# Transformer block: differential and sparse attention heads, gated MLP, final norm

A Trainium2 kernel in raw Bass, and a series of changes to it. Each change is traced through the code, then its result is given.

SP streams weight chunks into the three `raw` slots; ACT copies each into `w_hi`, and GpSimd subtracts to get `w_lo`, so that PE multiplies split pairs into PSUM. Attention runs as a static list of 100 slots, and a planner on the host spreads the pieces of the projection jobs over 105 steps between them. PE computes scores, transposes and products, ACT the exponentials and copies, DVE the bias sums and evacuations. Counting semaphores such as `s_split`, `s_job`, `s_evac`, `s_exp` and `s_w1` order the engines. `blk` and `w1` share the space of `xres`, so `x` is loaded a second time after the compression jobs.

## The inputs

The reference program's inputs, by name, type and shape:

~~~text
x: float32 [1, 512, 1024]
norm1: float32 [1, 1024]
w_in: float32 [1, 1024, 2840]
lambda_q1: float32 [1, 64]
lambda_k1: float32 [1, 64]
lambda_q2: float32 [1, 64]
lambda_k2: float32 [1, 64]
diff_subln: float32 [1, 128]
cmp_pos_k: float32 [1, 32, 64]
cmp_w1_k: float32 [1, 2048, 256]
cmp_w2_k: float32 [1, 256, 64]
cmp_pos_v: float32 [1, 32, 64]
cmp_w1_v: float32 [1, 2048, 256]
cmp_w2_v: float32 [1, 256, 64]
nsa_norm: float32 [1, 512]
w_out: float32 [1, 1024, 1024]
norm2: float32 [1, 1024]
w_gate: float32 [1, 1024, 2816]
w_up: float32 [1, 1024, 2816]
w_down: float32 [1, 2816, 1024]
rel_bias: float32 [32, 12]
final_norm: float32 [1024]
~~~

## The kernel

This version passes the check below. Parts that the changes do not touch are left out, as marked.

~~~python
import math
from contextlib import ExitStack
import numpy as np
import concourse.bass as bass
from concourse import mybir
F32 = mybir.dt.float32
F32R = mybir.dt.float32r
ALU = mybir.AluOpType
ACT = mybir.ActivationFunctionType
AX = mybir.AxisListType
P = 128
D = 1024
T = 512
NT = T // P
KT = D // P
DIFF_HEADS, HD = 4, 64
NSA_HEADS, GROUPS = 8, 2
HEADS_PER_GROUP = NSA_HEADS // GROUPS
NHEADS = DIFF_HEADS + NSA_HEADS
N_BUCKETS, MAX_DISTANCE = 32, 128
CMP_LEN, CMP_STRIDE, CMP_HIDDEN = 32, 16, 256
N_CMP = (T - CMP_LEN) // CMP_STRIDE + 1
NC = 32
D_FF = 2816
FT = D_FF // P
EPS = 1e-6
NEG = 1e30
SCALE = HD ** -0.5
LAMBDA_INIT = 0.8 - 0.6 * math.exp(0.0)
COL = {"dq": 0, "dk": 512, "dv": 1024, "nq": 1536, "kc": 2048, "vc": 2176, "ksl": 2304, "vsl": 2432,
       "kw": 2560, "vw": 2688, "gt": 2816}
GATES = 24
WARM = 12
WARM_GAP = (5, 3, 5)
RAW_SLOTS = 3
SPLIT_SLOTS = 4
W1_SLOTS = 4
E_SLOTS = 4
BIAS_SLOTS = 3
LEAD_JOBS = 1
AHEAD = {"q": 4, "k": 4, "dq": 4, "dk": 6, "dv": -2, "hc": 4}
V_COLS = 2 * P + GATES
SLOT = 4 * V_COLS
def shape_constants():
    ident = np.eye(P, dtype=np.float32)
    dist = 255 - np.arange(384)
    half = N_BUCKETS // 2
    pos = np.maximum(dist, 1).astype(np.float32)
    far = half + (np.log(pos / half) / math.log(MAX_DISTANCE / half) * (N_BUCKETS - half)).astype(np.int32)
    bucket = np.where(dist < half, np.maximum(dist, 0), np.minimum(far, N_BUCKETS - 1))
    choice = np.zeros((N_BUCKETS, 384), np.float32)
    for j in range(384):
        if dist[j] >= 0:
            choice[bucket[j], j] -= 1.0
            choice[N_BUCKETS - 1, j] += 1.0
    causal = np.broadcast_to(np.where(dist < 0, np.float32(NEG), np.float32(0)), (NHEADS, 384))
    q = np.arange(T)[:, None]
    n = np.arange(NC)[None, :]
    hidden = (n * CMP_STRIDE + CMP_LEN - 1 > q) | (n >= N_CMP)
    cmask = np.where(hidden, np.float32(NEG), np.float32(0)).reshape(NT, P, NC).transpose(1, 0, 2)
    has = (np.arange(T) >= CMP_LEN - 1).astype(np.float32).reshape(NT, P).T
    return {"c_ident": ident, "c_choice": choice, "c_causal": np.ascontiguousarray(causal),
            "c_cmask": np.ascontiguousarray(cmask), "c_has": np.ascontiguousarray(has)}
PROJ_JOBS = [("q", 0), ("k", "ksl"), ("vg", 0), ("vg", 1), ("k", "kw"), ("q", 1),
             ("dq", 0), ("dk", 0), ("dv", (0, 0)), ("dv", (0, 1)), ("c", 0), ("c", 1), ("q", 2), ("dq", 1), ("h", 0), ("dk", 1),
             ("h", 1), ("q", 3), ("ht", 0), ("dq", 2), ("hc", 0), ("dk", 2), ("dv", (1, 0)), ("dv", (1, 1)), ("dk", 3),
             ("mt", 4), ("dq", 3), ("mt", 5), ("mt", 6)]
OUT_JOBS = [("mt", 7)] + [("og", (z // 4, z % 4)) for z in range(8)]
OUT_JOBS += [("mt", z) for z in range(4)]
LAST_JOBS = OUT_JOBS[-6:]
OUT_JOBS += [("od", (dh, t)) for dh in range(2) for t in range(NT)]
BASE_JOBS = 4
BEGIN = [(0, 0), (0, 1), (0, 2), (1, 0), (1, 1), (1, 2)] + [(j, kt) for kt in range(3, 8) for j in range(2)]
PIECES = {"ht": 1, "hc": 1, "mt": 1, "og": 4, "od": 4}
PIECE_US = {"h": 0.86, "ht": 0.45, "hc": 0.9, "mt": 0.45, "dv": 0.73}
ACT_UNITS = {"q": 2, "dq": 2, "k": 2, "dk": 2, "mt": 1}
DVE_UNITS = {"q": 2, "dq": 2, "k": 2, "dk": 2, "c": 2}
def plan_chunks():
    chunks = [j for j in PROJ_JOBS if j[0] not in ("h", "ht", "hc", "mt")]
    chunks += [("o", (dh, kc)) for kc2 in (2, 0) for dh in range(2) for kc in (kc2, kc2 + 1)]
    fill = len(chunks)
    for f in range(FT):
        chunks += [("gate", f), ("up", f)]
    chunks += [("down", (dh, kc)) for dh in range(2) for kc in range(FT // 2)]
    return chunks, fill
def plan_slots():
    slots = []
    groups = [(h, b) for h in range(2, NSA_HEADS) for b in range(2)]
    pairs = [(h, i) for h in range(DIFF_HEADS) for i in range(NT)]
    def nsa(h, b):
        slots.extend(("nsa", h, b, i) for i in range(NT))
    def diff(n):
        slots.extend(("diff", pairs[n][0], m, pairs[n][1]) for m in range(2))
    for b in range(2):
        nsa(0, b), nsa(1, b)
    for n in range(10):
        nsa(*groups[n])
        if n in (8, 9):
            slots.append(("cmp", 0, 0, 2 * (n - 8)))
        diff(n)
        if n in (8, 9):
            slots.append(("cmp", 0, 0, 2 * (n - 8) + 1))
    nsa(*groups[10]), nsa(*groups[11])
    for n in range(10, 4 * DIFF_HEADS):
        diff(n)
    return slots
def slot_us(slot):
    kind, _, b, i = slot
    if kind == "cmp":
        return 2.9
    us = (0.23, 0.24, 0.35, 0.46)[i]
    return us if kind == "diff" and b == 0 else us + 0.336 * (i + 1)
def hymba_block(nc, x, norm1, w_in, lambda_q1, lambda_k1, lambda_q2, lambda_k2, diff_subln,
                cmp_pos_k, cmp_w1_k, cmp_w2_k, cmp_pos_v, cmp_w1_v, cmp_w2_v, nsa_norm,
                w_out, norm2, w_gate, w_up, w_down, rel_bias, final_norm,
                c_ident, c_choice, c_causal, c_cmask, c_has, bias_scratch, bias_rows, out):
    chunks, n_fill = plan_chunks()
    jobs = PROJ_JOBS + OUT_JOBS
    slots = plan_slots()
    n_slots, n_jobs = len(slots), len(jobs)
    index = {c: k for k, c in enumerate(chunks)}
    job_of = {c: j for j, c in enumerate(jobs)}
    def late(c):
        return index[c] - n_fill + 1
    def chunks_of(j):
        kind, a = jobs[j]
        if kind == "vg":
            return index[("vg", 0)], index[("vg", 1)]
        if kind == "dv":
            return index[("dv", (a[0], 0))], index[("dv", (a[0], 1))]
        if kind in ("og", "od"):
            kc = 2 if kind == "og" else 0
            return index[("o", (a[0], kc))], index[("o", (a[0], kc + 1))]
        return index[jobs[j]], index[jobs[j]]
    free_job = {}
    for j in range(n_jobs):
        if jobs[j][0] not in ("h", "ht", "hc", "mt"):
            for k in chunks_of(j):
                free_job[k] = j
    frees = [[k for k in range(n_fill) if free_job[k] == j] for j in range(n_jobs)]
    def wanted(slot):
        kind, h, b, _ = slot
        if kind == "cmp":
            need = [("hc", 0)]
        elif kind == "nsa":
            need = [("q", h // 2), ("k", "kw" if b else "ksl")]
        else:
            need = [("dq", h), ("dk", h), ("dv", (h // 2, 1))]
        return [(job_of[x_], AHEAD[x_[0]]) for x_ in need]
    def needed(slot, kinds):
        return max([j + 1 for j, _ in wanted(slot) if jobs[j][0] in kinds] + [BASE_JOBS])
    last_diff_qk = {h: max(i for i, x_ in enumerate(slots) if x_[:2] == ("diff", h)) for h in range(DIFF_HEADS)}
    cmp_slot = [i for i, x_ in enumerate(slots) if x_[0] == "cmp"]
    cmp_last = cmp_slot[-1]
    last_nsa = max(i for i, x_ in enumerate(slots) if x_[0] == "nsa")
    late_head = min(x_[1] for x_ in slots[cmp_last:] if x_[0] == "nsa")
    assert all(x_[1] < late_head for x_ in slots[:cmp_slot[0]] if x_[0] == "nsa")
    n_steps = n_slots + 5
    pieces = [(j, p) for j in range(BASE_JOBS, n_jobs) for p in range(PIECES.get(jobs[j][0], 8))]
    at = pieces.index((job_of[("mt", 7)], 0))
    pieces[at:at + 4] = pieces[at + 1:at + 4] + pieces[at:at + 1]
    n_plan = sum(1 for j, _ in pieces if jobs[j] not in LAST_JOBS and jobs[j][0] != "od")
    first_slot = {("mt", 4): cmp_last + 6, ("mt", 7): last_nsa + 6}
    first_slot.update({(z, h): last_diff_qk[h - 2] - 1 for z in ("dq", "dk") for h in (2, 3)})
    def ready(j):
        return 1 + (ACT_UNITS.get(jobs[j][0], 0) > 1) + DVE_UNITS.get(jobs[j][0], 1)
    def after(j):
        kind, a = jobs[j]
        return [j - 2] + {"h": [job_of.get(("c", a))], "ht": [job_of[("h", 1)]], "hc": [job_of[("ht", 0)]]}.get(kind, [])
    ended = {j: -1 - ready(j) for j in range(BASE_JOBS)}
    piece_upto, done, lag = [], 0, 0.0
    while jobs[pieces[done][0]] != jobs[BASE_JOBS + LEAD_JOBS]:
        ended[pieces[done][0]] = -1
        done += 1
    lead = done
    own = [slot_us(x_) for x_ in slots] + [1.0] * 5
    cost = [PIECE_US.get(jobs[j][0], 0.69) for j, _ in pieces]
    due = [(s - ahead, 1 + max(n for n, (z, _) in enumerate(pieces) if z == j)) for s in range(n_slots)
           for j, ahead in wanted(slots[s]) if j >= BASE_JOBS]
    due.append((n_steps - 1, n_plan))
    for s in range(n_steps):
        rate = max((sum(cost[done:upto]) + sum(own[s:d + 1])) / (d + 1 - s) for d, upto in due if d >= s and (d < n_slots or s > last_nsa))
        lag = min(lag + rate - own[s], 4.0)
        if s - ended.get(job_of[("h", 1)], -9) in (3, 4):
            lag += 1.3
        must = max([upto for d, upto in due if d <= s] + [0])
        while done < n_plan:
            j, p = pieces[done]
            if s < first_slot.get(jobs[j], 0) or (done >= must and lag < cost[done] / 2):
                break
            if p == 0 and any(ended[z] + ready(z) - (z == j - 2) > s for z in after(j)):
                break
            if (j, p) == (job_of[("og", (0, 0))], 3) and ended[j - 1] + ready(j - 1) > s:
                break
            lag -= cost[done]
            done += 1
            ended[j] = s
        piece_upto.append(done)
    plan_to = pieces[done][0]
    rest = [j for j in range(plan_to, n_jobs) if jobs[j][0] != "od"]
    act_units, dve_units = ([[] for _ in range(n_steps + 6)] for _ in range(2))
    frees_in = [[] for _ in range(n_steps + 6)]
    at_act = at_dve = 0
    for j in range(BASE_JOBS, plan_to):
        frees_in[ended[j] + 1].append(j)
        n_act = ACT_UNITS.get(jobs[j][0], 0)
        for u in range(n_act):
            at_act = max(at_act, ended[j] + 1 + u)
            act_units[at_act].append((j, u))
        for u in range(DVE_UNITS.get(jobs[j][0], 1)):
            at_dve = max(at_dve, ended[j] + 1 + u + (n_act > 1))
            dve_units[at_dve].append((j, u))
    turned = [s for s in range(n_slots) if not (slots[s][0] == "diff" and slots[s][2] == 0)]
    turn = {s: n for n, s in enumerate(turned)}
    of_upto = [sum(1 for x_ in turned[:n + 1] if slots[x_][0] != "diff") for n in range(len(turned))]
    od_upto = [n + 1 - of_upto[n] for n in range(len(turned))]
    turns_upto = [sum(1 for x_ in turned if x_ <= s) for s in range(n_slots)]
    def bias_head(slot):
        return slot[1] if slot[0] == "diff" else DIFF_HEADS + slot[1]
    bias_order = []
    for s in slots:
        if s[0] != "cmp" and bias_head(s) not in bias_order:
            bias_order.append(bias_head(s))
    bias_first = {h: min(i for i, s in enumerate(slots) if s[0] != "cmp" and bias_head(s) == h) for h in bias_order}
    bias_last = {h: max(i for i, s in enumerate(slots) if s[0] != "cmp" and bias_head(s) == h) for h in bias_order}
    his = {"q": 2, "dq": 2, "k": 4, "dk": 2}
    mt_order = [a for kind, a in jobs if kind == "mt"]
    hi_before = [sum(his.get(jobs[i][0], 0) for i in range(j)) for j in range(n_jobs)]
    with ExitStack() as ctx:
        def sem(name):
            return ctx.enter_context(nc.semaphore(name))
        def sb(name, shape, dt=F32, stack=ctx):
            return stack.enter_context(nc.sbuf_tensor(name, shape, dt))
        ps = [ctx.enter_context(nc.psum_tensor(f"bank{b}", [P, 512], F32)) for b in range(8)]
        PROJ, SCORE, TURN, OUTP = ps[0:2], ps[2:4], ps[4:6], ps[6:8]
        GATE, UP = ps[6:8], ps[0:2]
        FOUR = [[ps[6], ps[7], ps[0], ps[1]], [ps[2], ps[3], ps[4], ps[5]]]
        ident = sb("ident", [P, P])
        cols = sb("cols", [P, 56])
        relb = sb("relb", [N_BUCKETS, NHEADS])
        cmask = sb("cmask", [P, NT, NC])
        has_cmp = sb("has_cmp", [P, NT])
        lam = sb("lam", [P, 8])
        w2 = sb("w2", [P, 2, 2, HD])
        stat = sb("stat", [P, 64])
        gates = sb("gates", [P, NT, GATES])
        ones = sb("ones", [P, P])
        nmax = sb("nmax", [P, 8])
        ssum = sb("ssum", [P, n_slots])
        dsum = sb("dsum", [P, DIFF_HEADS * NT])
        coef = sb("coef", [P, n_slots])
        cstat = sb("cstat", [P, NT, 4, NSA_HEADS])
        sq = sb("sq", [P, 512])
        eps = sb("eps", [P, 1])
        with ExitStack() as compress:
            blk = [sb(f"blk{i}", [P, 16, GROUPS, NC], F32, compress) for i in range(2)]
            w1 = sb("w1", [P, W1_SLOTS, 2 * CMP_HIDDEN], F32, compress)
        xres = sb("xres", [P, NT, D])
        xT_hi = sb("xT_hi", [P, KT, T], F32R)
        xT_lo = sb("xT_lo", [P, KT, T], F32R)
        raw = sb("raw", [P, RAW_SLOTS, SLOT])
        w_hi = sb("w_hi", [P, SPLIT_SLOTS, SLOT], F32R)
        w_lo = sb("w_lo", [P, SPLIT_SLOTS, SLOT], F32R)
        with ExitStack() as attention:
# ... lines 265 to 272 left out
            E = sb("E", [P, E_SLOTS, 512], F32, attention)
            PT = sb("PT", [P, 2, 512], F32, attention)
# ... lines 275 to 296 left out
        s_final_g = sem("s_final_g")
        s_raw = [sem(f"s_raw{i}") for i in range(RAW_SLOTS)]
        s_bias = [sem(f"s_bias{i}") for i in range(BIAS_SLOTS)]
        s_scratch, s_dup = sem("s_scratch"), [sem(f"s_dup{h}") for h in range(DIFF_HEADS)]
        s_spread = [sem(f"s_spread{i}") for i in range(3)]
        s_whi, s_split = sem("s_whi"), sem("s_split")
        s_job, s_chunk = sem("s_job"), sem("s_chunk")
        s_w1raw = [sem(f"s_w1raw{i}") for i in range(W1_SLOTS)]
        s_w1 = sem("s_w1")
        s_cols_t, s_cols = sem("s_cols_t"), sem("s_cols")
# ... lines 307 to 325 left out
        N_ROWS = 53
        def wv_hi(k):
            return w_hi[:, k % SPLIT_SLOTS, :]
        def wv_lo(k):
            return w_lo[:, k % SPLIT_SLOTS, :]
        def mix_hi(kt):
            return mixT[:, 2 * ((kt + 4) % KT), :]
        def mix_lo(kt):
            return mixT[:, 2 * ((kt + 4) % KT) + 1, :]
        def chunk_src(k):
            kind, a = chunks[k]
            if kind in ("o", "down"):
                w = w_out if kind == "o" else w_down
# ... lines 339 to 344 left out
            elif kind == "k":
                w, c0 = w_in, COL[a]
            elif kind == "dv":
                pair, half = a
                c0 = COL["dv"] + 2 * P * pair
                return w_in[0].rearrange("(k p) n -> p k n", p=P)[:, 4 * half:4 * half + 4, c0:c0 + 2 * P]
            elif kind == "q":
# ... lines 352 to 355 left out
        def chunk_cols(k):
            return SLOT if chunks[k][0] == "vg" else 1024
        turned_x = [(kt, (ps[2], ps[3], ps[4], ps[5], ps[2], ps[3], ps[4], ps[5])[kt]) for kt in range(KT)]
        block = ctx.enter_context(nc.Block())
        @block.sync
        def _(sp):
            def load_w1(first, last):
                for n in range(first, last):
                    kv, p = n // 8, n % 8
                    was = n - W1_SLOTS
                    if was < 0:
                        sp.wait_ge(s_norm, NT)
                    elif was % 8 == 7:
                        sp.wait_ge(s_job, job_of[("h", was // 8)] + 1)
                    else:
                        sp.wait_ge(s_w1, 7 * (was // 8) + was % 8 + 1)
                    src = (cmp_w1_k, cmp_w1_v)[kv][0].rearrange("(j p) n -> p j n", p=P)[:, 2 * p:2 * p + 2, :]
                    sp.dma_start(w1[:, n % W1_SLOTS, :].rearrange("p (k n) -> p k n", k=2), src).then_inc(s_w1raw[n % W1_SLOTS], 16)
            for t in range(NT):
                sp.dma_start(xres[:, t, :], x[0, t * P:(t + 1) * P, :]).then_inc(s_x[t], 16)
            def spread_bias(n):
                h = bias_order[n]
                if n >= 3:
                    sp.wait_ge(s_spread[n % 3], 16 * (n // 3))
                sp.dma_start(bias_rows[h, :, :], bias_scratch[h:h + 1, :].to_broadcast([P, 384])).then_inc(s_spread[n % 3], 16)
            for k in range(len(chunks)):
                if k == RAW_SLOTS:
                    for n, v in enumerate((lambda_q1, lambda_k1, lambda_q2, lambda_k2)):
                        sp.dma_start(lam_in[:, n, :], v[0].partition_broadcast(P)).then_inc(s_lamin, 16)
                    for n, v in enumerate((cmp_w2_k, cmp_w2_v)):
                        sp.dma_start(w2[:, n, :, :], v[0].rearrange("(m p) d -> p m d", p=P)).then_inc(s_small, 16)
                    sp.dma_start(cmask[:, :, :], c_cmask).then_inc(s_small, 16)
                    sp.dma_start(has_cmp[:, :], c_has).then_inc(s_small, 16)
                    sp.wait_ge(s_bvec, 1)
                    sp.dma_start(bias_scratch[:, :], bias_vec[:, :]).then_inc(s_scratch, 16)
                    sp.wait_ge(s_scratch, 16)
                    for n in range(3):
                        spread_bias(n)
                if k >= RAW_SLOTS:
                    sp.wait_ge(s_split, k - RAW_SLOTS + 1)
                dst = raw[:, k % RAW_SLOTS, :]
                signal = s_raw[k % RAW_SLOTS]
                if chunks[k][0] == "vg":
                    half = chunks[k][1]
                    w = w_in[0].rearrange("(k p) n -> p k n", p=P)[:, 4 * half:4 * half + 4, :]
                    dst = dst.rearrange("p (k n) -> p k n", k=4)
                    sp.dma_start(dst[:, :, 0:P], w[:, :, COL["vsl"]:COL["vsl"] + P]).then_inc(signal, 16)
                    sp.dma_start(dst[:, :, P:V_COLS], w[:, :, COL["vw"]:COL["gt"] + GATES]).then_inc(signal, 16)
                else:
                    src = chunk_src(k)
                    sp.dma_start(dst[:, 0:1024].rearrange("p (k n) -> p k n", k=src.shape[1]), src).then_inc(signal, 16)
                if 8 <= k < 8 + NHEADS - 3:
                    spread_bias(k - 5)
                if chunks[k] == ("c", 1):
                    load_w1(0, W1_SLOTS)
                if chunks[k] == ("dk", 2):
                    load_w1(W1_SLOTS, 12)
                if chunks[k] == ("dv", (1, 0)):
                    load_w1(12, 16)
                if chunks[k] == ("dv", (1, 1)):
                    sp.wait_ge(s_job, job_of[("h", 1)] + 1)
                    for t in range(NT):
                        sp.dma_start(xres[:, t, :], x[0, t * P:(t + 1) * P, :]).then_inc(s_x[t], 16)
            for t in range(NT):
                if t == NT - 1:
                    sp.wait_ge(s_ya, 1)
                sp.wait_ge(s_y, t + 1)
                sp.dma_start(out[0, t * P:(t + 1) * P, :], xres[:, t, :]).then_inc(s_out, 16)
            sp.wait_ge(s_out, 16 * NT)
        def raw_landed(eng, k):
            loads = sum(2 if chunks[m][0] == "vg" else 1 for m in range(k % RAW_SLOTS, k + 1, RAW_SLOTS))
            eng.wait_ge(s_raw[k % RAW_SLOTS], 16 * loads)
        @block.gpsimd
        def _(pool):
            pool.dma_start(ident[:, :], c_ident).then_inc(s_ident, 16)
            pool.dma_start(rows[0:8, :], norm1[0].rearrange("(k p) -> k p", p=P)).then_inc(s_rows, 16)
            pool.dma_start(rows[8:16, :], norm2[0].rearrange("(k p) -> k p", p=P)).then_inc(s_rows, 16)
            pool.dma_start(rows[16:17, :], diff_subln).then_inc(s_rows, 16)
            pool.dma_start(rows[17:21, :], nsa_norm[0].rearrange("(k p) -> k p", p=P)).then_inc(s_rows, 16)
            pool.dma_start(rows[21:37, :], cmp_pos_k[0].rearrange("(j l) d -> j (l d)", l=2)).then_inc(s_rows, 16)
            pool.dma_start(rows[37:53, :], cmp_pos_v[0].rearrange("(j l) d -> j (l d)", l=2)).then_inc(s_rows, 16)
            def split(k):
                n = chunk_cols(k)
                pool.wait_ge(s_whi, k + 1)
                nc.gpsimd.tensor_tensor(wv_lo(k)[:, 0:n], raw[:, k % RAW_SLOTS, 0:n],
                                        wv_hi(k)[:, 0:n].bitcast(F32), ALU.subtract).then_inc(s_split, 1)
            def double_keys(j):
                pool.wait_ge(s_evac, j + 1)
                for hd in range(2):
                    here, there = slice(hd * HD, (hd + 1) * HD), slice((1 - hd) * HD, (2 - hd) * HD)
                    for z in range(2):
                        k_ = k_diff[:, jobs[j][1] % 2, z, hd, :]
                        pool.dma_start(k_[there, :], k_[here, :]).then_inc(s_dup[jobs[j][1]], 16)
            for k in range(len(chunks)):
                split(k)
                if chunks[max(k - SPLIT_SLOTS, 0)][0] == "dk":
                    double_keys(job_of[chunks[k - SPLIT_SLOTS]])
            pool.wait_ge(s_final_g, 16)
            for t in range(NT - 1):
                pool.wait_ge(s_ss, 20 + t + 1)
                z = xres[:, t, 512:1024]
                nc.gpsimd.tensor_tensor(z, z, final_g[:, 512:1024], ALU.mult).then_inc(s_gx, 1)
        @block.tensor
        def _(pe):
            def three(o, a_hi, a_lo, b_hi, b_lo, first, last):
                nc.tensor.matmul(o, a_hi, b_hi, start=first, stop=False)
                nc.tensor.matmul(o, a_hi, b_lo, start=False, stop=False)
                return nc.tensor.matmul(o, a_lo, b_hi, start=False, stop=last)
            def turn_residual(i):
                kt, bank = turned_x[i]
                for t in range(NT):
                    mm = nc.tensor.transpose(bank[:, t * P:(t + 1) * P], xres[:, t, kt * P:(kt + 1) * P], ident[:, :])
                mm.then_inc(s_tp, 1)
            def keep_warm(n):
                for _ in range(n):
                    nc.tensor.matmul(ps[0][:, 3 * P:4 * P], ones[:, :], ones[:, :], start=True, stop=True)
            def columns(bank, k, kt):
                hi, lo = wv_hi(k)[:, kt * P:(kt + 1) * P], wv_lo(k)[:, kt * P:(kt + 1) * P]
                nc.tensor.matmul(bank[:, :], hi, xT_hi[:, kt, :], start=kt == 0, stop=False)
                nc.tensor.matmul(bank[:, :], hi, xT_lo[:, kt, :], start=False, stop=False)
                return nc.tensor.matmul(bank[:, :], lo, xT_hi[:, kt, :], start=False, stop=kt == KT - 1)
            def proj_piece(j, piece):
                kind, a = jobs[j]
                bank = PROJ[j % 2]
                if piece == 0 and j >= 4:
                    pe.wait_ge(s_evac, j - 1)
                if piece == 0 and kind not in ("h", "ht", "hc", "mt", "od"):
                    pe.wait_ge(s_split, chunks_of(j)[1] + 1)
                if kind in ("og", "od"):
                    dh, t = a
                    if t == 0 and dh == 0:
                        pe.wait_ge(s_evac, job_of[("mt", piece + (4 if kind == "og" else 0))] + 1)
                    f = piece + (4 if kind == "og" else 0)
                    kw, c = chunks_of(j)[piece // 2], (piece % 2) * 512
                    if kind == "od" and piece % 2 == 0:
                        pe.wait_ge(s_split, kw + 1)
                    mm = three(bank[:, :], mix_hi(f)[:, t * P:(t + 1) * P], mix_lo(f)[:, t * P:(t + 1) * P],
                               wv_hi(kw)[:, c:c + 512], wv_lo(kw)[:, c:c + 512], piece == 0, piece == 3)
                elif kind == "mt":
                    if a >= 4:
                        pe.wait_ge(s_of, of_upto[turn[last_nsa if a == 7 else cmp_last]])
                    else:
                        pe.wait_ge(s_scaled, a + 1)
                    for t in range(NT):
                        mm = nc.tensor.transpose(bank[:, t * P:(t + 1) * P], mix[:, t, a * P:(a + 1) * P], ident[:, :])
                elif kind in ("vg", "dv"):
                    half = a if kind == "vg" else a[1]
                    n = V_COLS if kind == "vg" else 2 * P
# ... lines 504 to 511 left out
                elif kind == "h":
                    n = 8 * a + piece
                    if piece == 0:
                        pe.wait_ge(s_evac, job_of[("c", a)] + 1)
                    pe.wait_ge(s_w1raw[n % W1_SLOTS], 16 * (n // W1_SLOTS + 1))
                    for jj in range(2):
                        mm = nc.tensor.matmul(bank[0:GROUPS * NC, 0:CMP_HIDDEN],
                                              blk[a][:, 2 * piece + jj, :, :].rearrange("p g n -> p (g n)"),
                                              w1[:, n % W1_SLOTS, jj * CMP_HIDDEN:(jj + 1) * CMP_HIDDEN],
                                              start=(piece == 0 and jj == 0), stop=(piece == 7 and jj == 1))
                    if piece < 7:
                        mm.then_inc(s_w1, 1)
# ... lines 524 to 530 left out
                elif kind == "hc":
                    pe.wait_ge(s_small, 16 * 4)
                    pe.wait_ge(s_evac, job_of[("ht", 0)] + 1)
                    for m in range(2):
                        nc.tensor.matmul(bank[0:HD, 0:GROUPS * NC], w2[:, 0, m, :], hid[:, 0, m * GROUPS * NC:(m + 1) * GROUPS * NC], start=m == 0, stop=m == 1)
# ... lines 536 to 543 left out
            def proj_job(j):
                for piece in range(PIECES.get(jobs[j][0], 8)):
                    proj_piece(j, piece)
            def scores(s):
                kind, h, b, i = slots[s]
                bank = SCORE[s % 2]
                pe.wait_ge(s_evac, needed(slots[s], ("q", "k", "dq", "dk", "hc")))
                if kind == "diff":
                    pe.wait_ge(s_dup[h], 64)
# ... lines 553 to 572 left out
            def turn_probs(s):
# ... lines 574 to 577 left out
                if kind == "diff":
                    pe.wait_ge(s_comb, sum(1 for z in turned[:n + 1] if slots[z][0] == "diff"))
                else:
                    pe.wait_ge(s_exp, s + 1)
# ... lines 582 to 587 left out
            def values(s):
# ... lines 589 to 592 left out
                bank = OUTP[n % 2]
                pe.wait_ge(s_evac, needed(slots[s], ("dv",)))
                pe.wait_ge(s_pt, n + 1)
                if n >= 2 and slots[turned[n - 2]][0] == "diff":
# ... lines 597 to 615 left out
            def turn_x(t, kts):
                for kt in kts:
                    mm = nc.tensor.transpose(ps[kt][:, t * P:(t + 1) * P], mix[:, t, kt * P:(kt + 1) * P], ident[:, :])
                    if t == NT - 1:
                        mm.then_inc(s_tp, 1)
# ... lines 621 to 633 left out
            for j, kt in BEGIN:
                pe.wait_ge(s_tlo, max(kt + 1, j + 1))
                if kt == 0:
                    pe.wait_ge(s_whi, j + 1)
# ... lines 638 to 664 left out
            for j, p in pieces[upto:]:
                if jobs[j] == ("od", (1, 2)) and p == 0:
                    pe.wait_ge(s_evac, job_of[("od", (0, 3))] + 1)
                    for i in range(4):
                        turn_residual(i)
                proj_piece(j, p)
            def rows_chunk(k, banks, first, last):
                kc = chunks[k][1][1]
                pe.wait_ge(s_split, k + 1)
                for kk in range(2):
                    f = 2 * kc + kk
                    hi, lo = wv_hi(k)[:, kk * 512:(kk + 1) * 512], wv_lo(k)[:, kk * 512:(kk + 1) * 512]
                    for t in (2, 3, 0, 1):
                        mm = three(banks[t][:, :], act_hi[:, f, t * P:(t + 1) * P], act_lo[:, f, t * P:(t + 1) * P],
                                   hi, lo, first and kk == 0, last and kk == 1)
                mm.then_inc(s_chunk, 1)
            def last_rows(k, banks):
                pe.wait_ge(s_split, k + 2)
                for t in range(NT):
                    for kw in (k, k + 1):
                        for kk in range(2):
                            f = 2 * chunks[kw][1][1] + kk
                            hi, lo = wv_hi(kw)[:, kk * 512:(kk + 1) * 512], wv_lo(kw)[:, kk * 512:(kk + 1) * 512]
                            mm = three(banks[t][:, :], act_hi[:, f, t * P:(t + 1) * P], act_lo[:, f, t * P:(t + 1) * P],
                                       hi, lo, False, kw == k + 1 and kk == 1)
                    mm.then_inc(s_last, 1)
            pe.wait_ge(s_tlo, KT + 4)
            pe.wait_ge(s_evac, n_jobs - (n_jobs - 1) % 2)
            pe.wait_ge(s_split, index[("up", 0)] + 1)
            for kind, bank in (("gate", GATE[0]), ("up", UP[0])):
                for kt in range(4):
# ... lines 696 to 723 left out
        def _(act):
            def weights_hi(k):
                if k >= len(chunks):
                    return
                n = chunk_cols(k)
                raw_landed(act, k)
                was = k - SPLIT_SLOTS
                if 0 <= was < n_fill:
                    act.wait_ge(s_job, free_job[was] + 1)
                elif was >= n_fill:
                    act.wait_ge(s_chunk, late(chunks[was]))
                nc.scalar.copy(wv_hi(k)[:, 0:n], raw[:, k % RAW_SLOTS, 0:n]).then_inc(s_whi, 1)
            def square(src, junk, col, n):
                if n >= 2:
                    act.wait_ge(s_ss, n - 1)
                nc.scalar.activation(junk, src, ACT.Square, accum_out=stat[:, col:col + 1]).then_inc(s_ss, 1)
            def root(a, b, width, bias=None):
                nc.scalar.activation(stat[:, 32 + a:32 + b], stat[:, a:b], ACT.Sqrt, scale=1.0 / width,
                                     bias=eps[:, 0:1] if bias is None else bias).then_inc(s_root, 1)
            def split_hi(n, kt, bank, gain):
                act.wait_ge(s_tp, n + 1)
                nc.scalar.activation(xT_hi[:, kt, :], bank[:, :], ACT.Copy, scale=cols[:, gain:gain + 1]).then_inc(s_thi, 1)
            def evac_hi(j, unit):
# ... lines 747 to 754 left out
                if kind in ("dq", "dk") and a >= 2:
                    act.wait_ge(s_qk, last_diff_qk[a - 2] + 1)
                if kind in ("q", "dq"):
                    q = q_nsa[:, 2 * a + unit, :] if kind == "q" else q_diff[:, a % 2, unit, :]
# ... lines 759 to 765 left out
            def gelu():
                act.wait_ge(s_evac, job_of[("h", 1)] + 1)
                nc.scalar.activation(hid_rows, hid_rows, ACT.Gelu_apprx_tanh).then_inc(s_gelu, 1)
            def compressed_key_hi():
                act.wait_ge(s_job, job_of[("hc", 0)] + 1)
                nc.scalar.copy(kc_s[0:HD, 0, :, :].rearrange("p g n -> p (g n)"),
                               PROJ[job_of[("hc", 0)] % 2][0:HD, 0:GROUPS * NC]).then_inc(s_kchi, 1)
            def load_bias(n):
                h = bias_order[n]
                if n >= BIAS_SLOTS:
                    act.wait_ge(s_add, bias_last[bias_order[n - BIAS_SLOTS]] + 1)
                act.wait_ge(s_spread[n % 3], 16 * (n // 3 + 1))
                base = bias_rows[h, 0, :]
                src = bass.AP(base.tensor, base.offset + 127, [[383, P], [1, 256]])
                act.dma_start(bias[:, n % BIAS_SLOTS, 256:512], src).then_inc(s_bias[n % BIAS_SLOTS], 16)
# ... lines 781 to 795 left out
            def copy_turned(s):
                if s not in turn:
                    return
                kind, h, b, i = slots[s]
                n = turn[s]
                w = 256 if kind == "cmp" else (i + 1) * P
                act.wait_ge(s_turn, n + 1)
                if n >= 2:
                    act.wait_ge(s_pv, n - 1)
                nc.scalar.copy(PT[:, n % 2, 0:w], TURN[n % 2][:, 0:w]).then_inc(s_pt, 1)
            def gather_diff(s):
                if s not in turn or slots[s][0] != "diff":
                    return
                _, h, _, i = slots[s]
                n = turn[s]
                bank = OUTP[n % 2]
                act.wait_ge(s_pv, n + 1)
                nc.scalar.copy(mix[:, i, h * P:(h + 1) * P], bank[:, 0:P])
                c = 4 * h + i
                nc.scalar.activation(bank[:, P:2 * P], bank[:, 0:P], ACT.Square, accum_out=stat[:, c:c + 1]).then_inc(s_odf, 1)
            def free_weights(j):
                for k in frees[j]:
                    weights_hi(k + SPLIT_SLOTS)
# ... lines 819 to 846 left out
            weights_hi(5)
            act.wait_ge(s_evac, BASE_JOBS)
            nc.scalar.activation(gates[:, :, :], gates[:, :, :], ACT.Exp, scale=-1.0).then_inc(s_gexp, 1)
            weights_hi(6)
# ... lines 851 to 884 left out
            def square_out(dh, t):
                act.wait_ge(s_evac, job_of[("od", (dh, t))] + 1)
                square(xres[:, t, dh * 512:(dh + 1) * 512], E[:, t % 2, :], 20 + 4 * dh + t, 8 + 4 * dh + t)
            for t in range(NT):
# ... lines 889 to 901 left out
            nc.scalar.copy(norm_b[:, :], ps[2][:, :]).then_inc(s_nb, 1)
            act.dma_start(final_g[:, :], final_norm.partition_broadcast(P)).then_inc(s_final_g, 16)
            for f in range(FT):
                weights_hi(index[("gate", f)] + SPLIT_SLOTS)
# ... lines 906 to 929 left out
        def _(dve):
            chain = [0]
            def link(ins):
                chain[0] += 1
                ins.then_inc(s_dve, 1)
                dve.wait_ge(s_dve, chain[0])
            inverted = [0]
            def invert(a, b):
                inverted[0] += 1
                dve.wait_ge(s_root, inverted[0])
                nc.vector.reciprocal(stat[:, 32 + a:32 + b], stat[:, 32 + a:32 + b]).then_inc(s_inv, 1)
                dve.wait_ge(s_inv, inverted[0])
            def scale_diff(h):
                m = mix[:, :, h * P:(h + 1) * P]
                r = stat[:, 32 + 4 * h:36 + 4 * h]
                nc.vector.tensor_tensor(m, m, r.unsqueeze(2).to_broadcast([P, NT, P]), ALU.mult).then_inc(s_scaled, 1)
            def split_lo(n, kt, bank, gain):
                dve.wait_ge(s_thi, n + 1)
                nc.vector.scalar_tensor_tensor(out=xT_lo[:, kt, :], in0=bank[:, :], scalar=cols[:, gain:gain + 1],
                                               in1=xT_hi[:, kt, :].bitcast(F32),
                                               op0=ALU.mult, op1=ALU.subtract).then_inc(s_tlo, 1)
            def evac(j, unit):
# ... lines 952 to 987 left out
                elif kind == "mt":
                    dve.wait_ge(s_mthi, mt_order.index(a) + 1)
                    gain = C_NSA + a - 4 if a >= 4 else C_SUB
                    ins = nc.vector.scalar_tensor_tensor(out=mix_lo(a), in0=bank[:, :], scalar=cols[:, gain:gain + 1],
# ... lines 992 to 1018 left out
            def evac_job(j):
                for u in range(DVE_UNITS.get(jobs[j][0], 1)):
                    evac(j, u)
            def add_bias(s):
# ... lines 1023 to 1035 left out
                nc.vector.tensor_tensor_reduce(out=bank[:, 0:n], in0=bank[:, 0:n],
                                               in1=bias[:, m % BIAS_SLOTS, 512 - n:512], scale=1.0, scalar=3.0e38,
                                               op0=ALU.add, op1=ALU.min, accum_out=nmax[:, s % 8:s % 8 + 1]).then_inc(s_add, 1)
            def weigh(s):
                kind, h, b, i = slots[s]
# ... lines 1041 to 1064 left out
            def gather(s):
# ... lines 1066 to 1071 left out
                if kind == "nsa":
                    dve.wait_ge(s_coefs, sum(1 for z in slots[:s] if z[0] == "nsa" and z[3] == NT - 1) + 1)
                    m = mix[:, i, 512 + h * HD:512 + (h + 1) * HD]
                    if b == 0 and h < late_head:
# ... lines 1076 to 1109 left out
            evac_job(0)
            dve.wait_ge(s_lamin, 16 * 4)
            for n in range(2):
                ins = nc.vector.tensor_tensor_reduce(out=sq[:, n * HD:(n + 1) * HD], in0=lam_in[:, 2 * n, :],
# ... lines 1114 to 1155 left out
            def add_residual(t, dh, banks):
                z = xres[:, t, dh * 512:(dh + 1) * 512]
                nc.vector.tensor_tensor(z, z, banks[t][:, :], ALU.add).then_inc(s_resid, 1)
            def sum_halves():
                nc.vector.tensor_tensor(stat[:, 20:24], stat[:, 20:24], stat[:, 24:28], ALU.add).then_inc(s_half, 1)
# ... lines 1161 to 1193 left out
            def final_scale(t):
                dve.wait_ge(s_gx, t + 1)
                nc.vector.tensor_scalar(xres[:, t, :], xres[:, t, :], stat[:, 56 + t:57 + t], None, ALU.mult).then_inc(s_y, 1)
# ... lines 1197 to 1207 left out
_INS = ["x", "norm1", "w_in", "lambda_q1", "lambda_k1", "lambda_q2", "lambda_k2", "diff_subln",
        "cmp_pos_k", "cmp_w1_k", "cmp_w2_k", "cmp_pos_v", "cmp_w1_v", "cmp_w2_v", "nsa_norm",
        "w_out", "norm2", "w_gate", "w_up", "w_down", "rel_bias", "final_norm"]
def kernel(**inputs):
# ... lines 1212 to 1219 left out
    for name, a in arrays.items():
        args.append(nc.dram_tensor(name, a.shape, mybir.dt.from_np(a.dtype), kind="ExternalInput").ap())
    args.append(nc.dram_tensor("bias_scratch", (NHEADS, 384), F32).ap())
    args.append(nc.dram_tensor("bias_rows", (NHEADS, P, 384), F32).ap())
    args.append(nc.dram_tensor("out_0_dram", (1, T, D), F32, kind="ExternalOutput").ap())
# ... lines 1225 to 1228 left out
~~~

## The check

Each version is built for the chip and then run in the instruction-level simulator with its race detector on. The run must end, and the outputs must be finite and agree with the reference within bounds. A version can fail by a data race (a PSUM bank conflict among them), a semaphore race, a deadlock, NaN or inf, wrong values, a read of memory that it has not written, or a refusal by the build. The simulator fills memory that was never written with NaN and refuses most reads of bytes that still belong to an earlier tile.

## Change 1, to the kernel above

~~~diff
--- before.py
+++ after.py
@@ -95,11 +95,11 @@
         nsa(0, b), nsa(1, b)
     for n in range(10):
         nsa(*groups[n])
-        if n in (8, 9):
-            slots.append(("cmp", 0, 0, 2 * (n - 8)))
+        if n in (6, 7):
+            slots.append(("cmp", 0, 0, 2 * (n - 6)))
         diff(n)
-        if n in (8, 9):
-            slots.append(("cmp", 0, 0, 2 * (n - 8) + 1))
+        if n in (6, 7):
+            slots.append(("cmp", 0, 0, 2 * (n - 6) + 1))
     nsa(*groups[10]), nsa(*groups[11])
     for n in range(10, 4 * DIFF_HEADS):
         diff(n)
~~~

The four `cmp` slots move two groups earlier in `plan_slots`, around the passes `n` = 6 and 7 of its loop instead of 8 and 9. Two things are to be checked: whether the planner places `("hc", 0)` in PE's order before the first `cmp` slot's `scores` waits for it, and whether `late_head` and the `s_of` waits of the `mt` jobs still cover every head's contributions to `mix`.

The first `cmp` slot becomes slot 56, so `wanted` makes `("hc", 0)` due in step 56 - 4 = 52. By the planner's arithmetic `("h", 1)` ends in step 44, `("ht", 0)` in 47 and `("dq", 2)` in 51; in step 52 `must` covers the `hc` piece and `after` permits it. DVE's two units for `("dq", 2)` fall in steps 53 and 54, and `at_dve` puts the `hc` unit in 54. `scores` of slot 56 waits for `s_evac` at 21, which that unit raises two steps ahead.

The `cmp` slots are 56, 59, 64 and 67. The nsa slots from 68 on belong to heads 6 and 7, so `late_head` is 6. Only heads 0 to 5 occur before slot 56, and the `assert` holds. `("mt", 4)` to `("mt", 6)` read the columns of heads 0 to 5, whose last nsa slot is 63; they wait for `s_of` at 52, the 48 nsa and 4 `cmp` slots up to 67. `("mt", 7)` waits for all 68, through slot 87. Every contribution precedes its transpose.

Verdict: it passes the check.

Result: the version passed the check.

## Change 2, to the kernel above

~~~diff
--- before.py
+++ after.py
@@ -408,11 +408,11 @@
                     spread_bias(k - 5)
                 if chunks[k] == ("c", 1):
                     load_w1(0, W1_SLOTS)
+                if chunks[k] == ("q", 3):
+                    load_w1(W1_SLOTS, 12)
                 if chunks[k] == ("dk", 2):
-                    load_w1(W1_SLOTS, 12)
+                    load_w1(12, 16)
                 if chunks[k] == ("dv", (1, 0)):
-                    load_w1(12, 16)
-                if chunks[k] == ("dv", (1, 1)):
                     sp.wait_ge(s_job, job_of[("h", 1)] + 1)
                     for t in range(NT):
                         sp.dma_start(xres[:, t, :], x[0, t * P:(t + 1) * P, :]).then_inc(s_x[t], 16)
~~~

The second and third `load_w1` calls move to after the chunks `("q", 3)` and `("dk", 2)`, and the `xres` reload moves to after `("dv", (1, 0))`. Two things are to be checked: whether the reload overwrites `blk` and `w1` only after their last reads, and whether no `weights_hi` holds ACT on a raw chunk queued behind `load_w1` waits while PE needs ACT to reach those `h` pieces.

The reload waits `sp.wait_ge(s_job, job_of[("h", 1)] + 1)`, which is 17. PE reads `blk` and `w1` in the matmuls of `("h", 0)` and `("h", 1)`, jobs 14 and 16, so those reads have ended when the wait passes. This place holds.

`load_w1(W1_SLOTS, 12)` stands after chunk 15, and its first load, `n` = 4, waits for `s_w1` at 1, raised by piece 0 of `("h", 0)`. Until then SP does not load chunk 16. Job 12, `("q", 2)`, frees chunk 12, and `free_weights` then calls `weights_hi(16)`, listed by `frees_in` one step after the job ends. `raw_landed` asks `s_raw[1]` for 96, while chunks 1, 4, 7, 10 and 13 give 80.

The planner ends job 12 in step 27, and `after` bars piece 0 of `("h", 0)` for three steps; it falls in step 31. Before it PE issues that step's `scores`, which reuses the `SCORE` bank of slot 29, two slots earlier, and so needs that slot's exponential. That exponential stands behind `weights_hi(16)` on ACT. ACT waits for SP, SP for PE, PE for ACT.

Verdict: it deadlocks.

Result: the version deadlocked.

~~~text
DeadlockException: Deadlock detected!
simulate(): machine quiescent with 12 timeline(s) still parked — deadlock:
  Core 0: ACT waits for SP, SP waits for PE, PE waits for ACT.
  Core 0: ACT is stuck at I-5068 (EventSemaphore, just before kernel.py:735): s_raw1 (Sem111) is 80 and must be >= 96. SP I-142 (DMACopy, kernel.py:406) would add 16, but comes 8 instructions after I-126, where SP is stuck; 26 more instructions would add to it.
  Core 0: SP is stuck at I-126 (DMACopy, kernel.py:373): s_w1 (Sem132) is 0 and must be >= 1. PE I-1483 (Matmult, kernel.py:518) would add 1, but comes 4 instructions after I-1477, where PE is stuck; 13 more instructions would add to it.
[cut]
~~~

## Change 3, to the kernel above

~~~diff
--- before.py
+++ after.py
@@ -408,11 +408,11 @@
                     spread_bias(k - 5)
                 if chunks[k] == ("c", 1):
                     load_w1(0, W1_SLOTS)
-                if chunks[k] == ("dk", 2):
+                if chunks[k] == ("dk", 1):
                     load_w1(W1_SLOTS, 12)
+                if chunks[k] == ("q", 3):
+                    load_w1(12, 16)
                 if chunks[k] == ("dv", (1, 0)):
-                    load_w1(12, 16)
-                if chunks[k] == ("dv", (1, 1)):
                     sp.wait_ge(s_job, job_of[("h", 1)] + 1)
                     for t in range(NT):
                         sp.dma_start(xres[:, t, :], x[0, t * P:(t + 1) * P, :]).then_inc(s_x[t], 16)
~~~

The second and third `load_w1` calls move to after the chunks `("dk", 1)` and `("q", 3)`, and the `xres` reload moves to after `("dv", (1, 0))`. Two things are to be checked: whether each `weights_hi` gets its raw chunk from SP without PE first finishing `h` pieces that need ACT's later work, and whether the reload starts only after the last reads of `blk` and `w1`.

SP enters `load_w1(W1_SLOTS, 12)` after chunk 14, `("dk", 1)`, and at `n` = 4 waits for `s_w1` at 1, raised by piece 0 of `("h", 0)`, job 14. Chunk 15 is not loaded yet. Job 11, `("c", 1)`, frees chunk 11, so `free_weights` calls `weights_hi(15)` one step after it ends, step 25 by the planner's arithmetic. `raw_landed` asks `s_raw[0]` for 112. Chunks 0, 6, 9 and 12 give one load each and chunk 3, a `vg`, two, which makes 96.

`after` bars piece 0 of `("h", 0)` until three steps past job 12's end, and it falls in step 31. Before that step PE must run `values`, whose `pe.wait_ge(s_pt, n + 1)` counts the copies of ACT's `copy_turned`. The copies it needs stand behind `weights_hi(15)` on ACT. PE stops on `s_pt`, `s_w1` stays 0, SP sends no chunk 15, and ACT stays where it is.

The reload waits for `s_job` at 17, past every `h` matmul that reads `blk` and `w1`, so its order is right; SP never reaches it.

Verdict: it deadlocks.

Result: the version deadlocked.

~~~text
DeadlockException: Deadlock detected!
simulate(): machine quiescent with 9 timeline(s) still parked — deadlock:
  Core 0: ACT waits for SP, SP waits for PE, PE waits for ACT.
  Core 0: ACT is stuck at I-5039 (EventSemaphore, just before kernel.py:735): s_raw0 (Sem110) is 96 and must be >= 112. SP I-138 (DMACopy, kernel.py:406) would add 16, but comes 8 instructions after I-122, where SP is stuck; 26 more instructions would add to it.
  Core 0: SP is stuck at I-122 (DMACopy, kernel.py:373): s_w1 (Sem132) is 0 and must be >= 1. PE I-1483 (Matmult, kernel.py:518) would add 1, but comes 61 instructions after I-1408, where PE is stuck; 13 more instructions would add to it.
[cut]
~~~
